# A change to a kernel

A Trainium2 kernel in Tile. Each change is traced through the code before it is run; then its result is given, and at the end why.

## The inputs

From the reference program:

~~~python
D_MODEL = 1024
BATCH = 1
SEQ = 1024
DEPTH = 1
PLE_DIM = 256
POOL_GROUPS = 4
POOL_WIDTH = D_MODEL // 2
POOL_GROUP_DIM = POOL_WIDTH // POOL_GROUPS
POOL_WINDOWS = (2, 4, 8, 16)
MAX_WINDOW = 16
LRU_WIDTH = D_MODEL
LRU_HEADS = 8
LRU_HEAD_DIM = LRU_WIDTH // LRU_HEADS
CONV_WIDTH = 4
LRU_C = 8.0
N_BRANCHES = 2
D_FF = ((8 * D_MODEL // 3 + 255) // 256) * 256
RMS_EPS = 1e-6
IN_COLS = POOL_WIDTH + 2 * LRU_WIDTH + N_BRANCHES * D_MODEL
kernel_name = "hybrid_pool_rglru_gated_block"
_drawn_inputs = setup_inputs
def setup_inputs(seed: int = 0) -> dict:
    key = jax.random.key(seed)
    ks = jax.random.split(key, 32)
    f32 = jnp.float32
    nrm = lambda k, shape, fan_in: jax.random.normal(k, shape, f32) * (fan_in ** -0.5)
    gain = lambda k, shape: 1.0 + 0.02 * jax.random.normal(k, shape, f32)
    small = lambda k, shape: 0.02 * jax.random.normal(k, shape, f32)
    u = jax.random.uniform(ks[14], (DEPTH, LRU_WIDTH), f32, 0.9, 0.999)
    s = u ** (1.0 / LRU_C)
    lru_lambda = jnp.log(s) - jnp.log1p(-s)
    return {
        "x": jax.random.normal(ks[0], (BATCH, SEQ, D_MODEL), f32),
        "p": jax.random.normal(ks[1], (DEPTH, BATCH, SEQ, PLE_DIM), f32),
        "norm1_g": gain(ks[2], (DEPTH, D_MODEL)),
        "w_in": nrm(ks[3], (DEPTH, D_MODEL, IN_COLS), D_MODEL),
        "b_gate": small(ks[4], (DEPTH, N_BRANCHES, D_MODEL)),
        "pool_w": nrm(ks[5], (DEPTH, POOL_GROUPS, POOL_GROUP_DIM, POOL_GROUP_DIM), POOL_GROUP_DIM),
        "pool_scale": 1.0 + 0.1 * jax.random.normal(ks[6], (DEPTH, POOL_WIDTH), f32),
        "pool_proj": nrm(ks[7], (DEPTH, POOL_WIDTH, D_MODEL), POOL_WIDTH),
        "conv_w": nrm(ks[8], (DEPTH, CONV_WIDTH, LRU_WIDTH), CONV_WIDTH),
        "conv_b": small(ks[9], (DEPTH, LRU_WIDTH)),
        "w_rg": nrm(ks[10], (DEPTH, LRU_HEADS, LRU_HEAD_DIM, LRU_HEAD_DIM), LRU_HEAD_DIM),
        "b_rg": small(ks[11], (DEPTH, LRU_HEADS, LRU_HEAD_DIM)),
        "w_ig": nrm(ks[12], (DEPTH, LRU_HEADS, LRU_HEAD_DIM, LRU_HEAD_DIM), LRU_HEAD_DIM),
        "b_ig": small(ks[13], (DEPTH, LRU_HEADS, LRU_HEAD_DIM)),
        "lru_lambda": lru_lambda,
        "lru_proj": nrm(ks[15], (DEPTH, LRU_WIDTH, D_MODEL), LRU_WIDTH),
        "w_out": nrm(ks[16], (DEPTH, D_MODEL, D_MODEL), D_MODEL),
        "norm2_g": gain(ks[17], (DEPTH, D_MODEL)),
        "w_ffn_in": nrm(ks[18], (DEPTH, D_MODEL, 2 * D_FF), D_MODEL),
        "w_ffn_out": nrm(ks[19], (DEPTH, D_FF, D_MODEL), D_FF),
        "ple_norm_g": gain(ks[20], (DEPTH, D_MODEL)),
        "w_ple_gate": nrm(ks[21], (DEPTH, D_MODEL, D_MODEL), D_MODEL),
        "w_ple_proj": nrm(ks[22], (DEPTH, PLE_DIM, D_MODEL), PLE_DIM),
        "final_g": gain(ks[23], (D_MODEL,)),
    }
def setup_inputs(seed=0):
    import zlib
    import numpy as np
    out = dict(_drawn_inputs(seed))
    spreads = {}
    factors = {'norm1_g': 5.045,
     'b_gate': 8.0,
     'b_rg': 8.0,
     'b_ig': 8.0,
     'norm2_g': 4.582,
     'ple_norm_g': 8.0,
     'final_g': 2.904}
    for name, (base, spread) in spreads.items():
        noise = np.random.default_rng([zlib.crc32(name.encode()), seed]).standard_normal(out[name].shape)
        drawn = base * np.exp(spread * noise) if base else spread * noise
        out[name] = __import__('jax').numpy.asarray(drawn.astype(out[name].dtype))
    for name, factor in factors.items():
        out[name] = (out[name] * factor).astype(out[name].dtype)
    return out
~~~

## The kernel

This version passes the check below. Parts that the changes do not touch are left out, as marked.

~~~python
from collections import deque
from contextlib import ExitStack
import concourse.bass as bass
import concourse.tile as tile
from concourse import mybir
from concourse._compat import with_exitstack
F32 = mybir.dt.float32
BF16 = mybir.dt.bfloat16
F32R = mybir.dt.float32r
AF = mybir.ActivationFunctionType
ALU = mybir.AluOpType
ET = mybir.EngineType
P = 128
D = 1024
T = 1024
H = 512
KD = D // P
DFF = 2816
NJ = DFF // P
PLE = 256
KP = PLE // P
NG = 4
NH = 8
EPS = 1e-6
LRU_C = 8.0
# ... lines 26 to 34 stand in the diff
PRODUCT = {1: ("A11", "B11", "A"), 2: ("A12", "B21", "B"), 3: ("S4", "B22", "C"),
           4: ("A22", "T4", "A"), 5: ("S1", "T1", "C"), 6: ("S2", "T2", "A"), 7: ("S3", "T3", "A")}
# ... lines 37 to 42 stand in the diff
    nc = tc.nc
    act, dve, pool, pe = nc.scalar, nc.vector, nc.gpsimd, nc.tensor
    cp = ctx.enter_context(tc.tile_pool(name="cp", bufs=1))
    ap_ = ctx.enter_context(tc.tile_pool(name="ap", bufs=1))
    dp = ctx.enter_context(tc.tile_pool(name="dp", bufs=1, space=bass.MemoryType.DRAM))
    pp = ctx.enter_context(tc.tile_pool(name="pp", bufs=8, space=bass.MemoryType.PSUM))
    ctx.enter_context(tc.manual_schedule(engines={ET.PE, ET.SP, ET.DVE, ET.Activation, ET.Pool}))
    def at(name, dt=F32):
        return ap_.tile([P, T], dt, name=name, tag="a", bufs=NA)
    def ps():
        return pp.tile([P, H], F32, name="ps", tag="ps")
    def spill(name):
        return dp.tile([P, T], F32, name=name, tag=name)
    LOW, HIGH = slice(0, H), slice(H, T)
# ... lines 57 to 59 left out
    for _ in range(NWARM):
# ... lines 61 to 71 left out
    def col(base, i):
        return cv[:, base + i:base + i + 1]
    def hi(op, x):
        act.copy(op[:, :x.shape[1]], x)
    def lo(op, x):
        n = x.shape[1]
        dve.tensor_tensor(op[:, H:H + n], x, op[:, :n].bitcast(F32), ALU.subtract)
    def split(x, name):
        ops = at(name, F32R), at(name, F32R)
        for op, s in zip(ops, (LOW, HIGH)):
            hi(op, x[:, s])
        for op, s in zip(ops, (LOW, HIGH)):
            lo(op, x[:, s])
        return ops
    def split_scaled(x, scale, name):
        ops = at(name, F32R), at(name, F32R)
        for op, s in zip(ops, (LOW, HIGH)):
            act.activation(op[:, :H], x[:, s], AF.Copy, scale=scale)
        for op, s in zip(ops, (LOW, HIGH)):
            dve.scalar_tensor_tensor(op[:, H:], x[:, s], scale, op[:, :H].bitcast(F32), ALU.mult,
                                     ALU.subtract)
        return ops
    class Raw:
        def __init__(self, src):
            self.src, self.tile = src, None
        def load(self):
            if self.tile is None:
                n = self.src.shape[-1]
                self.tile = at("wr")
                nc.sync.dma_start(self.tile[:, :n], self.src)
    class Direct:
        def __init__(self, raw, a, b):
            self.raw, self.a, self.b = raw, a, b
        def load(self):
            self.raw.load()
        def first(self):
            self.x = self.raw.tile[:, self.a:self.b]
            self.op = at("w", F32R)
            hi(self.op, self.x)
        def second(self):
            lo(self.op, self.x)
            del self.x
# ... lines 114 to 129 stand in the diff
                dve.tensor_sub(s2, s1, a11)
                return s2
            if "s34" not in self.s:
# ... lines 133 to 142 stand in the diff
        def load(self):
            if self.name in ("A11", "A12"):
                self.pair.r1.load()
            else:
                self.pair.r2.load()
        def first(self):
            self.x = self.pair.sum_of(self.name)
            self.op = at("w", F32R)
            hi(self.op, self.x)
        def second(self):
            lo(self.op, self.x)
            del self.x
    def mm3(bank, wop, c, xop, first, last, more=False):
        a, b = wop[:, c * P:(c + 1) * P], wop[:, H + c * P:H + (c + 1) * P]
        pe.matmul(bank, a, xop[:, :H], start=first, stop=False, skip_group_check=more)
        pe.matmul(bank, a, xop[:, H:], start=False, stop=False, skip_group_check=more)
        pe.matmul(bank, b, xop[:, :H], start=False, stop=last, skip_group_check=more)
    def mm6(banks, wop, c, xops, first, last):
        a, b = wop[:, c * P:(c + 1) * P], wop[:, H + c * P:H + (c + 1) * P]
        for w, s, f, e in ((a, LOW, first, False), (a, HIGH, False, False), (b, LOW, False, last)):
# ... lines 163 to 181 stand in the diff
    units = []
    inserted = deque()
    def drive():
        wseq, place = [], {}
        for u in units:
            for w in u.wops:
                if id(w) not in place:
                    place[id(w)] = len(wseq)
                    wseq.append(w)
        loaded = made = done = 0
        at_w = 0
        before = None
        def after():
# ... lines 195 to 238 stand in the diff
        else:
            sq = at("sq")
            act.activation(sq, x, AF.Square)
            dve.tensor_add(ss, ss, sq)
    class Rstd:
        def __init__(self, ss, t0=0, t1=T):
            self.ss, self.t0, self.t1, self.n = ss, t0, t1, (t1 - t0) // P
        def sums(self, last=None):
            n = self.n
            m = ps()
            for i in range(n):
                t = self.t0 + i * P
# ... lines 251 to 263 left out
        def spread(self, r=None, keep=True):
            r = self.r if r is None else r
            rep = at("rstd") if keep else None
            for b in range(0, self.n, 4):
                bank = ps()
                n = min(4, self.n - b)
                for i in range(n):
                    pe.matmul(bank[:, i * P:(i + 1) * P],
                              r[:, b + i:b + i + 1].broadcast_to([P, P]), ident, start=True, stop=True)
                if not keep:
                    return bank
                act.copy(rep[:, self.t0 + b * P:self.t0 + (b + n) * P], bank[:, :n * P])
            return rep
    class Acts:
        def __init__(self):
            self.op = {}
            self.a, self.b, self.t12 = {}, {}, {}
        def put(self, k, name, x):
            op = at("x" + name, F32R)
            hi(op, x)
            self.op[name, k] = op
            return op, x
        def top(self, k, x):
# ... lines 287 to 322 stand in the diff
        def unit(i, q):
            wname, xname, bname = PRODUCT[q]
            w = Sum(ws[i], wname)
            def emit():
                if (i, bname) not in banks:
# ... lines 328 to 335 stand in the diff
                    outs[i] = out_of(i)
                outs[i](q, banks[i, bname])
# ... lines 338 to 347 stand in the diff
    class Plain:
        def __init__(self, then1, then2):
            self.then = then1, then2
            self.z, self.left = None, {2, 3}
        def __call__(self, q, bank):
            if self.z is None:
                self.z = at("z"), at("z")
            self.left.discard(q)
            z1, z2 = self.z
            if q == 1:
                act.copy(z1[:, LOW], bank)
            elif q == 2:
                dve.tensor_add(z1[:, LOW], z1[:, LOW], bank)
            elif q == 6:
                act.copy(z1[:, HIGH], bank)
            elif q == 3:
                dve.tensor_add(z1[:, HIGH], z1[:, HIGH], bank)
            elif q == 5:
                act.copy(z2[:, HIGH], bank)
            elif q == 7:
                dve.tensor_add(z2[:, HIGH], z2[:, HIGH], bank)
            else:
                act.copy(z2[:, LOW], bank)
                self.then[1](z2)
            if q in (2, 3) and not self.left:
# ... lines 373 to 426 stand in the diff
                xa.top(k, xk[k])
            elif name == "B21":
                normed(xk[4 + k], col(C_G1, 4 + k))
                xa.bottom(k, xk[4 + k])
        xa.make(name)
    sc = cp.tile([P, 8, NH], F32, name="sc")
    e_, d_, s_, s2, acc, mx, nsp, psp = (sc[:, i, :] for i in range(8))
    def softplus():
        lam = cv[:, C_LAM:C_LAM + NH]
# ... lines 436 to 442 stand in the diff
        pool.tensor_scalar(acc, s2, 1.0 / 17, 1.0 / 15, ALU.mult, ALU.add)
        for q in (13, 11, 9, 7, 5, 3, 1):
            pool.tensor_mul(acc, acc, s2)
            pool.tensor_scalar(acc, acc, 1.0 / q, None, ALU.add)
        pool.tensor_mul(acc, acc, s_)
        pool.tensor_scalar(mx, lam, -1.0, 0.0, ALU.mult, ALU.max)
        pool.tensor_add(acc, acc, acc)
        pool.tensor_add(acc, acc, mx)
        pool.tensor_scalar(nsp, acc, -LRU_C, None, ALU.mult)
        pool.tensor_scalar(psp, acc, LRU_C, None, ALU.mult)
        yield 0.4
    gl_spill = [spill(f"gl{c}") for c in range(NH)]
    y_spill = [spill(f"y{c}") for c in range(NH)]
    g_spill = [spill(f"g{i}") for i in range(16)]
    m_spill = [spill(f"mx{i}") for i in range(NG)]
    def chain(c, z):
        wr = at("wrg")
# ... lines 460 to 466 stand in the diff
                                     ALU.mult, ALU.add)
            yield 1.3
        w = at("wrgo", F32R)
        xo = at("xc0", F32R), at("xc1", F32R)
# ... lines 471 to 481 stand in the diff
            def emit():
                banks.extend((ps(), ps()))
                for i in (0, 1):
                    mm3(banks[i], w, i, xo[h], True, True)
            def post():
                s = (LOW, HIGH)[h]
                act.activation(r[:, s], banks[0], AF.Sigmoid, bias=col(C_BR, c))
                act.activation(ig[:, s], banks[1], AF.Sigmoid, bias=col(C_BI, c))
# ... lines 490 to 516 stand in the diff
        yield 2.3
        dve.tensor_mul(ig, ig, gl)
        yield 1.2
        nc.sync.dma_start(y_spill[c], ig)
        have.add(("y", c))
    wpo = {}
    def pooling(gi, z):
        w = 2 << gi
        wr = at("wrp")
        nc.sync.dma_start(wr[:, :P], w_pool[:, gi * P:(gi + 1) * P])
        cur = z
        for i in range(gi + 1):
            d = 1 << i
            nxt = at("ws")
            pool.tensor_copy(nxt[:, :d], cur[:, :d])
            dve.tensor_add(nxt[:, d:], cur[:, d:], cur[:, :T - d])
            cur = nxt
            yield 1.3
        dve.tensor_mul(cur[:, :w], cur[:, :w], icnt[:, :w])
        dve.tensor_sub(cur[:, :w], cur[:, :w], z[:, :w])
        dve.scalar_tensor_tensor(cur[:, w:], cur[:, w:], 1.0 / w, z[:, w:], ALU.mult, ALU.subtract)
        yield 1.6
        wo = at("wpo", F32R)
        xo = at("pl0", F32R), at("pl1", F32R)
# ... lines 541 to 547 stand in the diff
        yield 1.6
        banks = []
        mx_ = at("mx")
        def emit():
            banks.extend((ps(), ps()))
            mm6(banks, wo, 0, xo, True, True)
        def post():
            for b, s in zip(banks, (LOW, HIGH)):
                act.activation(mx_[:, s], b, AF.Copy, scale=col(C_PS, gi))
            nc.sync.dma_start(m_spill[gi], mx_)
            have.add(("mx", gi))
        inserted.append(Unit([], emit, post))
        yield 0.5
    ZP, ZL, ZG, ZS = 0, 4, 12, 20
# ... lines 562 to 567 stand in the diff
            act.activation(z, z, AF.Gelu_apprx_tanh)
            nc.sync.dma_start(gl_spill[i - ZG], z)
            have.add(("gl", i - ZG))
        def gate(z):
            act.activation(z, z, AF.Sigmoid, bias=col(C_BG, i - ZS))
            nc.sync.dma_start(g_spill[i - ZS], z)
        return gate if i >= ZS else gelu if i >= ZG else lru if i >= ZL else pool_
    zs = []
    rest = [(ZP, ZP + 1), (ZP + 2, ZP + 3)] + [(ZS + i, ZS + i + 1) for i in range(0, 16, 2)]
    for c in range(0, NH, 2):
        zs += [(ZL + c, ZL + c + 1), (ZG + c, ZG + c + 1)] + rest[:2]
# ... lines 579 to 586 stand in the diff
            banks = {}
            parts = [(a, min(a + 4, nk)) for a in range(0, nk, 4)]
            for a, b in parts:
                w = Direct(raws, a * P, b * P)
                def emit(m=m, w=w, a=a, b=b, banks=banks):
                    if a == 0:
                        banks[m] = ps(), ps()
                    xs = xs_of()
                    for k in range(a, b):
                        mm6(banks[m], w.op, k - a, xs[k], k == 0, k == nk - 1)
                def post(m=m, b=b, banks=banks):
                    if b == nk:
                        done(m, banks[m])
                def before(m=m, a=a):
                    if pre is not None:
                        pre(m, a)
                units.append(Unit([w], emit, post, before, us=1.36 * (b - a)))
    mixed, ys = {}, {}
    t0 = {}
    gate_of = {}
    def load_gate(i):
        gate_of[i] = at("g")
        nc.sync.dma_start(gate_of[i], g_spill[i])
# ... lines 610 to 637 stand in the diff
            load_gate(m + 1)
    def done_pproj(m, banks):
        g = gate_of.pop(m)
        for b, s in zip(banks, (LOW, HIGH)):
            dve.tensor_mul(g[:, s], g[:, s], b)
        t0[m] = g
    plain([w_pproj[m] for m in range(KD)], NG, lambda: mixed, done_pproj, pre_pproj)
# ... lines 645 to 653 stand in the diff
        g = gate_of.pop(8 + m)
        for b, s in zip(banks, (LOW, HIGH)):
            dve.tensor_mul(g[:, s], g[:, s], b)
        dve.tensor_add(g, g, t0.pop(m))
        ms[m] = split(g, "m")
    plain([w_lru[m] for m in range(KD)], KD, lambda: ys, done_lru, pre_lru)
    h_spill = [spill(f"h{m}") for m in range(KD)]
    va = Acts()
    xr = {}
    def load_xr(m):
        xr[m] = at("xr")
        nc.sync.dma_start(xr[m], xT[m])
# ... lines 666 to 689 left out
    plain([w_out[m] for m in range(KD)], KD, lambda: ms, done_out, pre_out)
    f_spill = [spill(f"f{j}") for j in range(NJ)]
    def pre_fin(name):
        if name == "B11":
            if "pre" in state:
                return
            state["pre"] = True
        elif name != "T1":
            va.make(name)
        if name == "B21":
            state["norm2"].sums()
            n2 = state["norm2"]
            ratio = cp.tile([P, 8], F32, name="ratio")
            dve.reciprocal(ratio, norm1.r)
            dve.tensor_mul(ratio, ratio, n2.r)
            state["ratio"] = ratio
        if name == "T2":
# ... lines 707 to 713 stand in the diff
            g, u = self.g, self.u
            if q == 1:
                act.copy(g[:, LOW], bank)
            elif q == 2:
                dve.tensor_add(g[:, LOW], g[:, LOW], bank)
            elif q == 6:
                act.copy(g[:, HIGH], bank)
            elif q == 3:
                dve.tensor_add(g[:, HIGH], g[:, HIGH], bank)
            elif q == 5:
                act.copy(u[:, HIGH], bank)
            elif q == 7:
# ... lines 726 to 778 stand in the diff
        nc.sync.dma_start(es[m], e_spill[m])
    def ple_gate(m, s, bank, ss, last=False):
        hm = hs[m][:, s]
        g = state["gp"] = at("pg")
        g = g[:, :H]
        dve.tensor_mul(g, bank, state["rstd3"][:, s])
# ... lines 785 to 823 left out
    plain([w_pg[m] for m in range(KD - NHOLD)], KD, lambda: v2, done_pg, pre_pg)
# ... lines 825 to 829 left out
    for p, s in enumerate((LOW, HIGH)):
        for m in range(KD - NHOLD, KD):
            bank = []
            def emit(p=p, m=m, bank=bank):
                bank.append(ps())
                for k in range(KD):
                    if p == 1 and m == KD - NHOLD and k == 5:
                        halves[0] = Rstd(state["ss4"], 0, H)
                        halves[0].sums()
                    mm3(bank[0], tails[m][k // 4].op, k % 4, v2[k][p], k == 0, k == KD - 1)
                if p == 1 and m == KD - NHOLD:
                    rep = halves[0].spread(keep=False)
                    todo.extend((rep, i, LOW) for i in range(KD))
            def post(p=p, m=m, s=s, bank=bank):
# ... lines 844 to 852 left out
                rep = n4.spread(keep=False)
                for i in range(KD):
                    store(rep, i, HIGH)
            def pre(p=p, m=m):
# ... lines 857 to 860 left out
def kernel(**inputs):
# ... lines 862 to 865 left out
    def cols(v):
        return v.reshape(-1, P).T
    def tiles(w):
        k, m = w.shape
        return np.ascontiguousarray(
            w.reshape(k // P, P, m // P, P).transpose(2, 1, 0, 3)).reshape(m // P, P, k)
    vec = np.concatenate([
        cols(a["norm1_g"][0]), cols(a["b_gate"][0].reshape(-1)), cols(a["pool_scale"][0]),
# ... lines 874 to 879 stand in the diff
        "vec": vec,
        "w_in": tiles(a["w_in"][0]),
        "w_rgig": np.concatenate([a["w_rg"][0], a["w_ig"][0]], axis=2),
        "w_pool": a["pool_w"][0].transpose(1, 0, 2).reshape(P, NG * P),
        "w_pproj": tiles(a["pool_proj"][0]),
# ... lines 885 to 891 stand in the diff
    arrays = {k: np.ascontiguousarray(v) for k, v in arrays.items()}
    nc = bacc.Bacc("TRN2", target_bir_lowering=False, num_devices=1)
    args = [nc.dram_tensor(k, v.shape, F32, kind="ExternalInput").ap() for k, v in arrays.items()]
    args.append(nc.dram_tensor("outT", (KD, P, T), F32, kind="ExternalOutput").ap())
# ... lines 896 to 899 left out
    return np.ascontiguousarray(got.reshape(D, T).T).reshape(1, T, D)
~~~

## The check

Each version is built for the chip and then run in the instruction-level simulator with its race detector on. The run must end, and the outputs must be finite and agree with the reference within bounds. A version can fail by a data race, a semaphore race, a deadlock, NaN or inf, wrong values, a read of memory that it has not written, or a refusal by the build. The simulator fills memory that was never written with NaN and refuses most reads of bytes that still belong to an earlier tile. Tile gives a tile its slot at its first write; tiles of one tag take their slots in the order in which the code first writes them, while other ready work may be reordered; a deadlock over slots is found when the kernel is built.

## Change 1, to the kernel above

~~~diff
--- before.py
+++ after.py
@@ -26,9 +26,10 @@
 NA = 51
 NWARM = 10
 NHOLD = 4
-CHUNKS = ((0, 8), (8, 16), (16, 22))
+CHUNKS = ((0, 4), (4, 8), (8, 11))
 AHEAD = 2
 LOADS = 5
+RATE = 0.5
 C_G1, C_BG, C_PS, C_CW, C_CB, C_BR, C_BI, C_LAM, C_G2, C_G3, C_GF = (
     0, 8, 24, 28, 60, 68, 76, 84, 92, 100, 108)
 NCONST = 116
@@ -37,6 +38,7 @@
 class Unit:
     def __init__(self, wops, emit, post=None, pre=None, us=2.7):
         self.wops, self.emit, self.post, self.pre, self.us = wops, emit, post, pre, us
+        self.ahead, self.loads = AHEAD, LOADS
 @with_exitstack
 def hybrid_block(ctx: ExitStack, tc: tile.TileContext, xT, pT, vec, w_in, w_rgig, w_pool,
                  w_pproj, w_lru, w_out, w_fin, w_fout, w_pg, w_pp, outT):
@@ -114,16 +116,19 @@
     class PairOf:
         def __init__(self, src1, src2):
             self.r1, self.r2, self.s = Raw(src1), Raw(src2), {}
+            self.n = src1.shape[-1] // 2
         def sum_of(self, name):
-            a11, a12 = self.r1.tile[:, LOW], self.r1.tile[:, HIGH]
-            a21, a22 = self.r2.tile[:, LOW], self.r2.tile[:, HIGH]
+            n = self.n
+            low, high = slice(0, n), slice(H, H + n)
+            a11, a12 = self.r1.tile[:, :n], self.r1.tile[:, n:2 * n]
+            a21, a22 = self.r2.tile[:, :n], self.r2.tile[:, n:2 * n]
             if name[0] == "A":
                 return {"A11": a11, "A12": a12, "A21": a21, "A22": a22}[name]
             if name in ("S1", "S2"):
                 if "s12" not in self.s:
                     self.s["s12"] = at("s12")
                 t = self.s["s12"]
-                s1, s2 = t[:, LOW], t[:, HIGH]
+                s1, s2 = t[:, low], t[:, high]
                 if name == "S1":
                     dve.tensor_add(s1, a21, a22)
                     return s1
@@ -133,10 +138,10 @@
                 self.s["s34"] = at("s34")
             t = self.s["s34"]
             if name == "S3":
-                dve.tensor_sub(t[:, LOW], a11, a21)
-                return t[:, LOW]
-            dve.tensor_sub(t[:, HIGH], a12, self.s["s12"][:, HIGH])
-            return t[:, HIGH]
+                dve.tensor_sub(t[:, low], a11, a21)
+                return t[:, low]
+            dve.tensor_sub(t[:, high], a12, self.s["s12"][:, high])
+            return t[:, high]
     class Sum:
         def __init__(self, pair, name):
             self.pair, self.name = pair, name
@@ -163,19 +168,37 @@
             for bank, xop in zip(banks, xops):
                 pe.matmul(bank, w, xop[:, s], start=f, stop=e)
     background = deque()
+    have = set()
     credit = [0.0]
+    def step(g):
+        try:
+            return next(g)
+        except StopIteration:
+            background.remove(g)
+            return 0.0
     def run_background(us):
-        credit[0] = min(credit[0] + us, 4.0)
-        while background and credit[0] > 0:
-            g = background[0]
-            try:
-                cost = next(g)
-            except StopIteration:
-                background.popleft()
-                continue
-            credit[0] -= cost
-            if len(background) > 1:
-                background[0], background[1] = background[1], background[0]
+        credit[0] = min(credit[0] + us, 3.0)
+        waiting = []
+        while credit[0] > 0:
+            g = next((g for g in list(background)[:3] if g not in waiting), None)
+            if g is None:
+                return
+            cost = step(g)
+            if cost is None:
+                waiting.append(g)
+            else:
+                credit[0] -= cost
+                if g in background and len(background) > 1 and background[0] is g:
+                    background[0], background[1] = background[1], background[0]
+    def force(*keys):
+        while any(k not in have for k in keys):
+            assert background or inserted, keys
+            for g in list(background)[:3]:
+                step(g)
+            while inserted:
+                u = inserted.popleft()
+                u.emit()
+                u.post()
     def finish(g):
         for _ in g:
             pass
@@ -195,44 +218,32 @@
             if before is not None and before.post is not None:
                 before.post()
         for u in units:
-            while True:
-                extra = inserted.popleft() if inserted else None
-                if extra is None:
-                    break
+            while inserted:
                 after()
-                before = extra
-                extra.emit()
-                run_background(0.5)
+                before = inserted.popleft()
+                before.emit()
             after()
             before = u
             for w in u.wops:
                 at_w = max(at_w, place[id(w)])
-            ahead = getattr(u, "ahead", AHEAD)
-            while loaded < len(wseq) and loaded <= at_w + ahead + 1 + LOADS:
+            last = min(at_w + u.ahead, len(wseq) - 1)
+            while loaded < len(wseq) and loaded <= last + 1 + u.loads:
                 wseq[loaded].load()
                 loaded += 1
-            while done < len(wseq) and done <= at_w + ahead:
-                if made <= done:
-                    wseq[made].first()
-                    made += 1
+            while done < made and done <= last:
                 wseq[done].second()
                 done += 1
-                if made < len(wseq) and made <= at_w + ahead + 1:
-                    wseq[made].first()
-                    made += 1
+            while made < len(wseq) and made <= last + 1:
+                wseq[made].first()
+                made += 1
+            while done <= at_w:
+                wseq[done].second()
+                done += 1
             if u.pre is not None:
                 u.pre()
-            run_background(u.us * 0.42)
+            run_background(u.us * RATE)
             u.emit()
         after()
-    def need(key):
-        while key not in have:
-            g = background[0]
-            try:
-                next(g)
-            except StopIteration:
-                background.popleft()
-    have = set()
     def add_square(x, ss, first):
         if first:
             act.activation(ss, x, AF.Square)
@@ -287,36 +298,38 @@
             self.a[k] = x
         def bottom(self, k, x):
             self.b[k] = x
+        def source(self, k, name):
+            a, b = self.a.get(k), self.b.get(k)
+            if name == "B11":
+                return a[:, LOW]
+            if name == "B21":
+                return b[:, LOW]
+            if name == "B22":
+                return b[:, HIGH]
+            if name == "T1":
+                self.t12[k] = at("t12")
+                x = self.t12[k][:, LOW]
+                dve.tensor_sub(x, a[:, HIGH], a[:, LOW])
+            elif name == "T2":
+                x = self.t12[k][:, HIGH]
+                dve.tensor_sub(x, b[:, HIGH], self.t12[k][:, LOW])
+            elif name == "T3":
+                x = a[:, HIGH]
+                dve.tensor_sub(x, b[:, HIGH], x)
+            else:
+                x = b[:, LOW]
+                dve.tensor_sub(x, x, self.t12[k][:, HIGH])
+            return x
         def make(self, name):
             before = None
             for k in range(4):
-                a, b = self.a.get(k), self.b.get(k)
-                if name == "B11":
-                    x = a[:, LOW]
-                elif name == "T1":
-                    self.t12[k] = at("t12")
-                    x = self.t12[k][:, LOW]
-                    dve.tensor_sub(x, a[:, HIGH], a[:, LOW])
-                elif name == "B21":
-                    x = b[:, LOW]
-                elif name == "T2":
-                    x = self.t12[k][:, HIGH]
-                    dve.tensor_sub(x, b[:, HIGH], self.t12[k][:, LOW])
-                elif name == "B22":
-                    x = b[:, HIGH]
-                elif name == "T3":
-                    x = a[:, HIGH]
-                    dve.tensor_sub(x, b[:, HIGH], x)
-                else:
-                    x = b[:, LOW]
-                    dve.tensor_sub(x, x, self.t12[k][:, HIGH])
-                now = self.put(k, name, x)
+                now = self.put(k, name, self.source(k, name))
                 if before is not None:
                     lo(*before)
                 before = now
             lo(*before)
     ORDER = ("B11", "T1", "B21", "T2", "B22", "T3", "T4")
-    def strassen(acts, pairs, out_of, pre=None):
+    def strassen(acts, pairs, out_of, pre=None, nk=4, last=None):
         ws = [PairOf(*p) for p in pairs]
         banks = {}
         outs = {}
@@ -328,8 +341,8 @@
                     banks[i, bname] = ps()
                 bank = banks[i, bname]
                 first = q in (1, 2, 5)
-                for k in range(4):
-                    mm3(bank, w.op, k, acts.op[xname, k], first and k == 0, k == 3,
+                for k in range(nk):
+                    mm3(bank, w.op, k, acts.op[xname, k], first and k == 0, k == nk - 1,
                         not first)
             def post():
                 if i not in outs:
@@ -338,10 +351,13 @@
             u = Unit([w], emit, post)
             if pre is not None and i == 0:
                 u.pre = lambda: pre(xname)
+            elif last is not None and i == len(pairs) - 1:
+                u.pre = lambda: last(q)
             return u
         n = len(pairs)
-        seq = [(i, q) for q in (1, 5, 2, 6, 3, 7) for i in (0, 1)] + [(2, 1), (0, 4), (1, 4)]
-        for i in range(2, n - 1):
+        seq = [(i, q) for q in (1, 5, 2, 6, 3, 7) for i in range(3)] + [(3, 1)]
+        seq += [(i, 4) for i in range(3)]
+        for i in range(3, n - 1):
             seq += [(i, 5), (i, 2), (i, 6), (i, 3), (i, 7), (i + 1, 1), (i, 4)]
         seq += [(n - 1, q) for q in (5, 6, 3, 7, 2, 4)]
         units.extend(unit(i, q) for i, q in seq)
@@ -373,54 +389,49 @@
                 self.then[0](z1)
     ps_raw = [at("pr") for _ in range(KP)]
     xk = [at("x") for _ in range(KD)]
-    nc.sync.dma_start(ps_raw[0], pT[0])
-    wpp = [Raw(w_pp[m]) for m in range(KD)]
-    wpp_ops = [Direct(r, 0, PLE) for r in wpp]
-    wpp[0].load()
-    nc.sync.dma_start(ps_raw[1], pT[1])
+    wpp_ops = [Direct(Raw(w_pp[m]), 0, PLE) for m in range(KD)]
+    for k in range(KP):
+        nc.sync.dma_start(ps_raw[k], pT[k])
+        wpp_ops[k].load()
     act.dma_start(cv, vec)
-    wpp[1].load()
-    for k in range(2):
+    for k in range(KD):
         nc.sync.dma_start(xk[k], xT[k])
-    wpp[2].load()
-    wpp[3].load()
+        if KP + k < KD:
+            wpp_ops[KP + k].load()
     e_spill = [spill(f"e{m}") for m in range(KD)]
     pops = [split(r, "p") for r in ps_raw]
     ss1 = at("ss")
     norm1 = Rstd(ss1)
-    def load_x(k):
-        nc.sync.dma_start(xk[k], xT[k])
+    state = {}
     def ple_unit(m):
         banks = []
         w = wpp_ops[m]
         def emit():
             banks.extend((ps(), ps()))
-            if m == KD - 1:
+            if m == 5:
                 norm1.sums()
             for k in range(KP):
                 mm6(banks, w.op, k, pops[k], k == 0, k == KP - 1)
+            if m == 6:
+                state["rstd1"] = norm1.spread()
         def post():
             e = at("e")
             act.copy(e[:, LOW], banks[0])
             dve.tensor_copy(e[:, HIGH], banks[1])
             nc.sync.dma_start(e_spill[m], e)
         def pre():
-            if m < 3:
-                load_x(2 + 2 * m)
-                load_x(3 + 2 * m)
-            add_square(xk[m], ss1, m == 0)
+            if m < KD // 2:
+                for k in (2 * m, 2 * m + 1):
+                    add_square(xk[k], ss1, k == 0)
         u = Unit([w], emit, post, pre)
-        u.ahead = 3 if m < 3 else 9
+        u.ahead = 2 if m < 4 else 2 * m - 5
         return u
     for m in range(KD):
         units.append(ple_unit(m))
     xa = Acts()
-    state = {}
     def normed(x, g):
         dve.scalar_tensor_tensor(x, x, g, state["rstd1"], ALU.mult, ALU.mult)
     def pre_z(name):
-        if "rstd1" not in state:
-            state["rstd1"] = norm1.spread()
         for k in range(4):
             if name == "B11":
                 normed(xk[k], col(C_G1, k))
@@ -436,7 +447,7 @@
         act.activation(e_, lam, AF.Abs)
         act.activation(e_, e_, AF.Exp, scale=-1.0)
         pool.tensor_scalar(d_, e_, 2.0, None, ALU.add)
-        yield 0.4
+        yield None
         dve.reciprocal(d_, d_)
         pool.tensor_mul(s_, e_, d_)
         pool.tensor_mul(s2, s_, s_)
@@ -460,7 +471,7 @@
         nc.sync.dma_start(wr[:, :2 * P], w_rgig[c])
         xc = at("xc")
         act.activation(xc, z, AF.Identity, scale=col(C_CW, 3 * NH + c), bias=col(C_CB, c))
-        yield 1.2
+        yield None
         for j in (2, 1, 0):
             d = 3 - j
             dve.scalar_tensor_tensor(xc[:, d:], z[:, :T - d], col(C_CW, j * NH + c), xc[:, d:],
@@ -471,11 +482,12 @@
         hi(w, wr[:, :2 * P])
         hi(xo[0], xc[:, LOW])
         hi(xo[1], xc[:, HIGH])
-        yield 0.8
+        yield None
         lo(w, wr[:, :2 * P])
         lo(xo[0], xc[:, LOW])
+        yield 1.1
         lo(xo[1], xc[:, HIGH])
-        yield 1.6
+        yield 0.7
         r, ig = at("r"), at("ig")
         def half(h):
             banks = []
@@ -490,27 +502,27 @@
                 have.add(("rg", c, h))
             return Unit([], emit, post)
         inserted.append(half(0))
-        yield 0.3
+        yield None
         inserted.append(half(1))
         while ("rg", c, 1) not in have:
-            yield 0.7
+            yield None
         th, q = at("th"), at("q")
         act.activation(th, r, AF.Tanh, scale=psp[:, c:c + 1])
         act.activation(r, r, AF.Exp, scale=nsp[:, c:c + 1])
-        yield 1.2
         act.activation(q, r, AF.Square)
         dve.tensor_mul(ig, ig, xc)
         yield 1.2
+        yield None
         dve.scalar_tensor_tensor(th, q, 1.0, th, ALU.add, ALU.mult)
         dve.tensor_scalar(th, th, 0.0, None, ALU.max)
         yield 1.9
         act.activation(th, th, AF.Sqrt)
         pool.memset(th[:, 0:1], 1.0)
+        while ("gl", c) not in have:
+            yield None
         gl = at("gl")
-        while ("gl", c) not in have:
-            yield 0.5
         nc.sync.dma_start(gl, gl_spill[c])
-        yield 1.2
+        yield None
         dve.tensor_mul(ig, ig, th)
         yield 1.2
         dve.tensor_tensor_scan(ig, r, ig, 0.0, ALU.mult, ALU.add)
@@ -541,7 +553,7 @@
         hi(wo, wr[:, :P])
         hi(xo[0], cur[:, LOW])
         hi(xo[1], cur[:, HIGH])
-        yield 0.8
+        yield None
         lo(wo, wr[:, :P])
         lo(xo[0], cur[:, LOW])
         lo(xo[1], cur[:, HIGH])
@@ -562,6 +574,8 @@
     def then(i):
         def lru(z):
             background.append(chain(i - ZL, z))
+            if i == ZL + NH - 1:
+                background.append(begin_mixed())
         def pool_(z):
             background.append(pooling(i, z))
         def gelu(z):
@@ -579,8 +593,11 @@
         rest = rest[2:]
     zs += rest
     background.append(softplus())
+    def last_z(q):
+        if q == 6:
+            have.add("free")
     strassen(xa, [(w_in[a], w_in[b]) for a, b in zs],
-             lambda i: Plain(then(zs[i][0]), then(zs[i][1])), pre_z)
+             lambda i: Plain(then(zs[i][0]), then(zs[i][1])), pre_z, last=last_z)
     def plain(srcs, nk, xs_of, done, pre=None, cols=0):
         for m, src in enumerate(srcs):
             raws = Raw(src)
@@ -610,28 +627,25 @@
     def reload(src, into, key, name):
         x = at(name)
         nc.sync.dma_start(x, src)
-        yield 0.2
-        into[key] = split(x, name)
+        yield None
+        yield None
+        ops = into[key] = at(name, F32R), at(name, F32R)
+        hi(ops[0], x[:, LOW])
+        hi(ops[1], x[:, HIGH])
+        yield None
+        lo(ops[0], x[:, LOW])
+        lo(ops[1], x[:, HIGH])
+        have.add((name, "op", key))
         yield 1.4
-    def start_mixed():
-        while background:
-            run_background(1e9)
-        for u in inserted:
-            pass
+    def begin_mixed():
+        while "free" not in have or any(("mx", g) not in have for g in range(NG)):
+            yield None
+        for gi in range(NG):
+            background.append(reload(m_spill[gi], mixed, gi, "mx"))
+        load_gate(0)
     def pre_pproj(m, a):
         if m == 0:
-            while any(("y", c) not in have for c in range(NH)) or any(
-                    ("mx", g) not in have for g in range(NG)):
-                if background:
-                    credit[0] = 0
-                    run_background(3.0)
-                while inserted:
-                    e = inserted.popleft()
-                    e.emit()
-                    e.post()
-            for gi in range(NG):
-                finish(reload(m_spill[gi], mixed, gi, "mx"))
-            load_gate(0)
+            force(*[("y", c) for c in range(NH)], *[("mx", "op", g) for g in range(NG)])
             for c in range(NH):
                 background.append(reload(y_spill[c], ys, c, "y"))
         if m + 1 < KD:
@@ -645,9 +659,10 @@
     ms = {}
     def pre_lru(m, a):
         if m == 0 and a == 0:
-            while background:
-                run_background(1e9)
+            force(*[("y", "op", c) for c in range(4)])
             load_gate(8)
+        if m == 0 and a == 4:
+            force(*[("y", "op", c) for c in range(4, NH)])
         if a == 0 and m + 1 < KD:
             load_gate(8 + m + 1)
     def done_lru(m, banks):
@@ -707,7 +722,7 @@
             state["rep2"] = state["norm2"].spread(state["ratio"])
     class Gated:
         def __init__(self, j):
-            self.j, self.g, self.u = j, None, None
+            self.j, self.g, self.u, self.left = j, None, None, 7
         def __call__(self, q, bank):
             if self.g is None:
                 self.g, self.u = at("fg"), at("fu")
@@ -726,53 +741,96 @@
                 dve.tensor_add(u[:, HIGH], u[:, HIGH], bank)
             else:
                 dve.tensor_mul(u[:, LOW], bank, state["rep2"][:, LOW])
-            self.seen = getattr(self, "seen", 0) + 1
-            if self.seen == 7:
-                rep = state["rep2"]
-                dve.tensor_mul(g, g, rep)
-                act.activation(g, g, AF.Silu)
-                dve.tensor_mul(u[:, HIGH], u[:, HIGH], rep[:, HIGH])
+            self.left -= 1
+            if not self.left:
                 background.append(self.last())
         def last(self):
-            yield 0.1
-            dve.tensor_mul(self.u, self.u, self.g)
+            rep, g, u = state["rep2"], self.g, self.u
+            dve.tensor_mul(g, g, rep)
+            act.activation(g, g, AF.Silu)
+            dve.tensor_mul(u[:, HIGH], u[:, HIGH], rep[:, HIGH])
+            yield 1.9
+            yield None
+            dve.tensor_mul(u, u, g)
+            f_tile[self.j] = u
             yield 1.2
-            nc.sync.dma_start(f_spill[self.j], self.u)
-            have.add(("f", self.j))
-    strassen(va, [(w_fin[j], w_fin[NJ + j]) for j in range(NJ)], Gated, pre_fin)
-    hs, fs = {}, {}
-    v2 = {}
+            if self.j % 2:
+                background.append(hidden_ops(self.j // 2))
+    f_tile = {}
+    f_spill = {(n, k): dp.tile([P, T], F32, name=f"f{n}_{k}", tag=f"f{n}_{k}")
+               for n in ORDER for k in range(NJ // 2)}
+    def hidden_ops(k):
+        acts = Acts()
+        acts.top(k, f_tile.pop(2 * k))
+        acts.bottom(k, f_tile.pop(2 * k + 1))
+        for name in ORDER:
+            x = acts.source(k, name)
+            yield 0.7
+            op, _ = acts.put(k, name, x)
+            yield None
+            lo(op, x)
+            nc.sync.dma_start(f_spill[name, k], op.bitcast(F32))
+            yield 0.7
+        have.add(("f", k))
+    hs, v2 = {}, {}
+    class Loaded:
+        def __init__(self, k0, n):
+            self.k0, self.n, self.op = k0, n, {}
+        def make(self, name):
+            for k in range(self.n):
+                self.op[name, k] = at("f" + name, F32R)
+                nc.sync.dma_start(self.op[name, k].bitcast(F32), f_spill[name, self.k0 + k])
+    class Residual:
+        def __init__(self, c, i):
+            self.c, self.i, self.left = c, i, [4, 3]
+        def __call__(self, q, bank):
+            h = hs[2 * self.i], hs[2 * self.i + 1]
+            for t, s in {1: ((0, LOW),), 2: ((0, LOW),), 6: ((0, HIGH),), 3: ((0, HIGH),),
+                         5: ((1, HIGH),), 7: ((1, HIGH),), 4: ((1, LOW),)}[q]:
+                dve.tensor_add(h[t][:, s], h[t][:, s], bank)
+                self.left[t] -= 1
+                if not self.left[t] and self.c == len(CHUNKS) - 1:
+                    done_fout(2 * self.i + t)
+    def done_fout(m):
+        if "ss3" not in state:
+            state["ss3"] = at("ss")
+            first = True
+        else:
+            first = False
+        v2[m] = split_scaled(hs[m], col(C_G3, m), "v2")
+        add_square(hs[m], state["ss3"], first)
+    def load_h(i):
+        for m in (2 * i, 2 * i + 1):
+            hs[m] = at("h")
+            nc.sync.dma_start(hs[m], h_spill[m])
+    chunks = [Loaded(k0, k1 - k0) for k0, k1 in CHUNKS]
+    def next_chunk(c):
+        def last(q):
+            if c == len(CHUNKS):
+                return
+            if q == 6:
+                force(*[("f", k) for k in range(CHUNKS[c][1])])
+            for name in {6: ("B11", "T1"), 3: ("B21",), 7: ("T2",), 2: ("B22",), 4: ("T3",)}.get(q, ()):
+                chunks[c].make(name)
+            if c == 0 and q in (2, 4):
+                for i in {2: (0, 1), 4: (2,)}[q]:
+                    load_h(i)
+        return last
+    strassen(va, [(w_fin[j], w_fin[NJ + j]) for j in range(NJ)], Gated, pre_fin,
+             last=next_chunk(0))
+    for c, (k0, k1) in enumerate(CHUNKS):
+        def pre_fout(name, c=c):
+            if name == "B11":
+                chunks[c].make("T4")
+                if c == 0:
+                    load_h(3)
+        strassen(chunks[c], [(w_fout[2 * i, :, k0 * 2 * P:k1 * 2 * P],
+                              w_fout[2 * i + 1, :, k0 * 2 * P:k1 * 2 * P]) for i in range(KD // 2)],
+                 lambda i, c=c: Residual(c, i), pre_fout, k1 - k0, next_chunk(c + 1))
     def run_all():
         while background:
-            run_background(1e9)
-    def pre_fout(c, m, a):
-        j0, j1 = CHUNKS[c]
-        if m == 0 and a == 0:
-            run_all()
-            if c == 0:
-                for j in range(j0, j1):
-                    finish(reload(f_spill[j], fs, j, "f"))
-            if c + 1 < len(CHUNKS):
-                for j in range(*CHUNKS[c + 1]):
-                    background.append(reload(f_spill[j], fs, j, "f"))
-        if c == 0 and a == 0:
-            for i in ((0, 1) if m == 0 else (m + 1,)):
-                if i < KD:
-                    hs[i] = at("h")
-                    nc.sync.dma_start(hs[i], h_spill[i])
-    def done_fout(c, m, banks):
-        for b, s in zip(banks, (LOW, HIGH)):
-            dve.tensor_add(hs[m][:, s], hs[m][:, s], b)
-        if c == len(CHUNKS) - 1:
-            if m == 0:
-                state["ss3"] = at("ss")
-            v2[m] = split_scaled(hs[m], col(C_G3, m), "v2")
-            add_square(hs[m], state["ss3"], m == 0)
-    for c, (j0, j1) in enumerate(CHUNKS):
-        plain([w_fout[m, :, j0 * P:j1 * P] for m in range(KD)], j1 - j0,
-              lambda j0=j0, j1=j1: [fs[j] for j in range(j0, j1)],
-              lambda m, banks, c=c: done_fout(c, m, banks),
-              lambda m, a, c=c: pre_fout(c, m, a))
+            for g in list(background)[:3]:
+                step(g)
     es = {}
     def load_e(m):
         es[m] = at("e")
@@ -874,6 +932,7 @@
         cols(a["conv_w"][0].reshape(-1)), cols(a["conv_b"][0]), cols(a["b_rg"][0].reshape(-1)),
         cols(a["b_ig"][0].reshape(-1)), cols(a["lru_lambda"][0]), cols(a["norm2_g"][0]),
         cols(a["ple_norm_g"][0]), cols(a["final_g"])], axis=1)
+    blocks = [2 * k + i for k0, k1 in CHUNKS for i in (0, 1) for k in range(k0, k1)]
     arrays = {
         "xT": a["x"][0].T.reshape(KD, P, T),
         "pT": a["p"][0, 0].T.reshape(KP, P, T),
@@ -885,7 +944,7 @@
         "w_lru": tiles(a["lru_proj"][0]),
         "w_out": tiles(a["w_out"][0]),
         "w_fin": tiles(a["w_ffn_in"][0]),
-        "w_fout": tiles(a["w_ffn_out"][0]),
+        "w_fout": tiles(a["w_ffn_out"][0].reshape(NJ, P, D)[blocks].reshape(DFF, D)),
         "w_pg": tiles(a["w_ple_gate"][0]),
         "w_pp": tiles(a["w_ple_proj"][0]),
     }
~~~

### Trace

1. Hunks in order.
 - `CHUNKS` now counts pairs of hidden blocks; `RATE` is new; `Unit` gets `ahead` and `loads`.
 - `PairOf` takes a width `n`: `wr`, `s12` and `s34` slices.
 - `run_background`, `step`, `force`; generators may yield `None`.
 - `drive`: order of `second`, `first` and the catch-up loop.
 - `Acts.source` is split out of `make`.
 - `strassen`: `nk`, `last`, and a start over three pairs instead of two (PSUM tag `ps`, 8 buffers).
 - Prologue: loads, `norm1` sums and spread moved into units 5 and 6.
 - Yields in `softplus`, `chain`, `pooling`; `reload` and `begin_mixed`; waits in `pre_pproj` and `pre_lru`.
 - Gated output is turned into seven operands spilled to `f_spill[n, k]`; `Loaded`, `Residual`, `next_chunk`.
 - `w_fout` rows permuted on the host.

2. `drive`. At unit u, `last` is u+2. Seconds run over what was made earlier (through u+2), then `first` makes u+3, then `while done <= at_w` catches up. At unit 0 nothing is made: firsts make 0..3, then second 0 runs. At unit 1, seconds 1..3 run and first 4. Each operand has both halves before `u.emit()`. At the end `last` is clamped to `len(wseq)-1` and the made loop by `made < len(wseq)`. Closed.

3. Partial width. Chunk (8, 11) gives sources of 768 columns, so n = 384. `a12` is `[:, 384:768]`; `high` is `[512:896]`. `hi` writes `op[:, :384]`, `lo` writes `op[:, 512:896]`, and `mm3` with c = 0..2 reads `[0:384]` and `[512:896]`. No column beyond the written ones is read. S4 reads `self.s["s12"][:, high]`, which S2 wrote; q order 5, 6, 3 puts S1, S2, S4 in that order, also in the tail `(5, 6, 3, 7, 2, 4)`.

4. Is the row permutation right? `blocks` for (0, 4) is 0,2,4,6,1,3,5,7. The first half meets `acts.top(k, f 2k)`, the second `acts.bottom(k, f 2k+1)`. The slice `k0*2*P:k1*2*P` covers exactly those eight blocks. For (8, 11): 16,18,20,17,19,21 at columns 16P..22P. It agrees.

5. `source` in `hidden_ops`. T3 overwrites `a[:, HIGH]`, whose last other reader was T1's subtraction. T4 overwrites `b[:, LOW]` after B21's `lo`, which precedes it in the same generator. T2 reads `t12` LOW unchanged. Values equal those of `make`. All 1024 columns of `op` are written before `nc.sync.dma_start(f_spill[name, k], op.bitcast(F32))`. Both DMA sides are F32 by bitcast, so no cast is asked of a hardware queue; the Trainium skill ties casts, with a float32r destination counted as one, to GpSimd's queue.
 The matmul then reads F32R bytes a DMA brought in. They were rounded when `act.copy` and the subtraction wrote them. Whether the builder wants a rounding producer there is not shown.

6. Are the spills written before they are read? `next_chunk(0)` at q == 6 calls `force(*[("f", k) for k in range(4)])`; chunk 1 forces 8, chunk 2 forces 11. `have.add(("f", k))` follows all seven DMAs. Reads are traced after writes of the same DRAM tile, so Tile orders them. Products use B11 at q 1 and T4 at q 4; B11..T3 are loaded during the previous tail and T4 by `pre_fout("B11")` at the first unit. Nothing is unmade when used.

7. `Residual`. q 1, 2, 6, 3 feed h[0], four times; q 5, 7, 4 feed h[1], three times: `[4, 3]` agrees. Bank A holds P1 at q 1, P1+P6 at q 6, then P7 and P4 are added, as in `Plain`. `h` rows 0..5 are loaded at the fin tail, 6 and 7 at the first fout unit, before any post of i = 3. `done_fout` runs only in the last chunk, once per row, and `ss3` is created by the first one.

8. PSUM. With three pairs, A lives from q 1 to q 4, C from q 5 to q 3, B only for q 2. During q 2 the banks are A×3, C×3 and one or two B: eight at most. An inserted gate unit needs two, its predecessor having been posted by `after()`: 6 + 2 = 8. `norm2` sums or spread take one at a time on top of 6 or 7. At (3, 1) the three Cs are gone. Two unfinished groups never share a bank, so one start flag cannot clear another's bits while it still accumulates; within A, only q 1 starts.

9. Could waiting generators starve? Only the first three are stepped. `begin_mixed` waits for "free" and the four `mx` keys; the pooling generators are appended earlier. A chain waits for `rg`, supplied by `inserted`, or `gl`, added by a gelu post. In `force`, `inserted` is drained each turn, and "free" is set in the last z pair at q 6, before `pre_pproj`. `load_gate(0)` runs in the same step that appends the reloads, so `gate_of[0]` exists before `done_pproj(0)`. The `y` reloads start after all `("y", c)`. It progresses.

10. Slots of tag "a", 51. At fout with chunk 0: operands 28, h 8, raws 6, `s12` 3, w 4 (u..u+3): 49. Near unit 11: raws 7, `s34` 3, w 4, `s12` freed by S4: 50. On top comes `hidden_ops(10)`: two f tiles, `t12`, one operand, about 4, so 53 or 54 by code order.
 Does this lock? The code-order count is not the real limit. If ACT or DVE stalls on a slot at unit u, PE still holds ready operands u..u+2, because their seconds were issued before. Those matmuls accumulate in banks whose earlier reads are done, and they free three w tiles: 54 − 3 = 51. It fits, narrowly.

11. The z start. At the T3 unit, operands plus a peak at 26, b 4, `t12` 4, raws 5, w 4, z at most 6: at most 49, plus a chain's `wr` and `xc`. `s34` is free there, as the S3 seconds ran at unit 15. Later the a tiles go, while `w`, `xo` and pooling tiles come: about 53 to 55 by code order, again with three w tiles releasable by PE. The background is metered by 1.35 per unit, so chains grow slowly. No certain overflow follows, but the margin is one or two tiles and lines left out take part.

12. Prologue. Squares 0..7 are issued in pre of m 0..3; `norm1.sums()` is at m 5, spread at m 6, and `normed` first runs at the z unit. `state` is defined before the units run. `ahead` reaches 9 at m = 7, making about ten z operands early, the same reach the old code used.

13. Weighing. Values, indices, PSUM banks and the order of spills and reloads all close. The riskiest new access is the slot demand of three started pairs plus `hidden_ops`. It is held by the ready operands that `while done < made and done <= last` leaves for PE. The DMA-produced F32R operand is a smaller doubt. The forecast is a pass, with a slot deadlock as the chief alternative.

Verdict before the run: it passes the check (chance of passing: 62 in 100).

### Result

The version deadlocked.

~~~text
DeadlockException: Deadlock detected!
Tile xB22_5390 (needed by I-5391, InstTensorCopy from kernel.py::77) is waiting for a slot of tag 'a' of pool 'ap' (bufs=51); all of that tag's slots are held by fg_5111, fg_5132, fg_5153, fu_5112, fu_5133, fu_5154, rstd_5314, s34_5294, s34_5343, s34_5361, t12_4803, t12_4807, t12_4812, t12_4817, w_5296, w_5345, w_5363, w_5380, wr_4856, wr_4892, wr_4925, wr_4961, wr_4994, wr_5340, xB11_4791, xB11_4793, xB11_4796, xB11_4799, xB21_5211, xB21_5213, xB21_5216, xB21_5219, xB22_5382, xB22_5384, xB22_5387, xT1_4805, xT1_4809, xT1_4814, xT1_4819, xT2_5299, xT2_5302, xT2_5306, xT2_5310, xr_4528, xr_4530 [cut]
If the tiles on a line above must be live at the same time, raise bufs= for their tag or give some of them another tag.
  line 955, in kernel: with tile.TileContext(nc) as tc:
~~~

## Trying a fix

The fourth `xB22` operand gets no slot. The printed holders make 45: 19 operands, `fg` and `fu` 6, `s34` 3, `t12` 4, `w` 4, `wr` 6, `rstd` 1, `xr` 2. The other six are cut, likely `xr`, making eight. Counting units from 0, `B22` is made at unit 12. The start over `range(3)` adds a third pair's tiles. `loaded <= last + 1 + u.loads` reaches `u + 8`, so unit 10 also loads the first raw tile of pair (3, 1), place 18, likely `wr_5340`: 52 in all. No `w` tile can go: three wait for `B22`, the fourth for its turn. A repair through the reach of the loads must hold that load past unit 12, yet have both raw tiles by unit 15, since `sum_of` slices `self.r2.tile` even for A11. Units of q 7 and 4 keep the full reach.

~~~diff
--- before.py
+++ after.py
@@ -350,4 +350,6 @@
                 outs[i](q, banks[i, bname])
             u = Unit([w], emit, post)
+            if i < 3 and q not in (7, 4):
+                u.loads = 2
             if pre is not None and i == 0:
                 u.pre = lambda: pre(xname)
~~~

The reach is `u + 5` up to unit 14, so place 18 loads at unit 13 and unit 12 needs exactly 51. Unit 15 reaches place 23, which loads pair 3's second raw tile, place 22, before its A11 is made. By then raw and `s34` tiles have gone, leaving about 49, and 50 while `T3` is made. The risk is the output start, where `hidden_ops(10)` rides on slots that finished `w` tiles give back. Chance of passing: 62 in 100.

The patched version passed the check.

The run confirms that the start of `va` now gets its slots; it was not run on a chip. The patch cures the fault for the check and keeps three started pairs. It gives up some of the early raw loads in every such start, z and output included. No shortage had shown at the z start, and the build had stopped before it reached the output start. The later totals, about 49 and 50, and the borrowed slots at the output start are estimates that the pass does not prove. That the unprinted holders are `xr` stays a guess.

## Why change 1 failed

The rule, from the message, is that a tag's first write waits while every slot of the tag is held; work that itself needs the awaited tile can give none back. The kernel before the change started with `for i in (0, 1)`. Two pairs open two fewer `fg` and `fu` tiles and one fewer `s34`, and need fewer raw tiles, which left room for `rep2`, spread at T2.

On a chip. The build stops while the instructions are being ordered, so no program exists and nothing reaches a chip.

The trace in hindsight. Step 11 is false in its relief, and step 10 is incomplete. Step 10 counted fout near unit 11 and step 11 the z start; neither counted the fin start, where `self.g, self.u = at("fg"), at("fu")` opens two tiles for each of three pairs and `state["rep2"]` adds one more.

Step 11 also carried over step 10's relief, "three w tiles releasable by PE". In fout the operands of a chunk are loaded before use, so that can hold there. In z and fin, apart from fin's B11 and T1, the operand is made in `u.pre()` of the first unit that uses it, and the prepared units of that product share it. `seq` and `last = min(at_w + u.ahead, len(wseq) - 1)` show this before any run.

Listing the holders at unit (0,3) from `PRODUCT`, `sum_of`, `drive`, `Acts` and `Gated`, with the reach of the raw loads and eight `xr`, would have given the shortage. The trace did name a slot deadlock as the chief alternative, but took a narrow margin for a pass. Step 13 rests on the same relief.

To carry over. When a change starts more products at once over one shared tag, count the live tiles at each `make` in every use of that schedule, tiles loaded ahead included. Count a tile as releasable only if none of its remaining readers needs the tile now being allocated, either directly or through work that must run before that reader.
